# A change to a kernel

A Trainium2 kernel in raw Bass. Each change is traced through the code before it is run; then its result is given, and at the end why.

## The inputs

From the reference program:

~~~python
D_MODEL = 1024
BATCH = 1
SEQ = 256
DEPTH = 2
HEAD_DIM = 64
HEADS_PER_GROUP = 8
DILATION_GROUPS = ((128, 1), (512, 4), (2048, 16))
N_GROUPS = len(DILATION_GROUPS)
N_ATTN_HEADS = N_GROUPS * HEADS_PER_GROUP
QKV_WIDTH = N_ATTN_HEADS * HEAD_DIM
ATTN_OUT = HEADS_PER_GROUP * HEAD_DIM
CONV_WIDTH = D_MODEL
CONV_K = 3
D_FF = ((8 * D_MODEL // 3) + 127) // 128 * 128
IN_WIDTH = 3 * QKV_WIDTH + 3 * CONV_WIDTH + 2 * D_MODEL
NUM_BUCKETS = 32
MAX_DISTANCE = 2048
BLOCK = 128
N_SUB = 3
EPS = 1e-6
NEG_INF = -1e30
MLSTM_INNER = 2 * D_MODEL
MLSTM_HEADS = 4
MLSTM_HEAD_DIM = MLSTM_INNER // MLSTM_HEADS
MLSTM_CONV = 4
QKV_BLOCK = 4
MLSTM_CHUNK = 128
S5_GROUP = 16
S5_GROUPS = D_MODEL // S5_GROUP
S5_STATE = 64
S5_CHUNK = 128
DT_MIN = 0.001
DT_MAX = 0.1
D_FF_2 = 2816
N_EXPERTS = 8
TOP_K = 2
N_EVEN = (DEPTH + 1) // 2
N_ODD = DEPTH // 2
DEEPNORM_ALPHA = (2 * DEPTH) ** 0.25
DEEPNORM_BETA = (8 * DEPTH) ** -0.25
LN_EPS = 1e-5
_drawn_inputs = setup_inputs
def setup_inputs(seed=0):
    out = dict(first_inputs(seed))
    for name, value in second_inputs(seed + 1).items():
        if name != "x":
            out[name + "_2"] = value
    return out
def setup_inputs(seed=0):
    import zlib
    import numpy as np
    out = dict(_drawn_inputs(seed))
    spreads = {}
    factors = {'ada_b_2': 3.736,
     'ln_mix_g_2': 3.49,
     'ln_mix_b_2': 3.45,
     'ln_ffn_g_2': 3.708,
     'ln_ffn_b_2': 3.578,
     'mlstm_conv_b_2': 8.0,
     'mlstm_norm_w_2': 8.0,
     'mlstm_skip_2': 8.0,
     's5_lambda_re_2': 64.0,
     's5_lambda_im_2': 64.0,
     's5_b_re_2': 64.0,
     's5_b_im_2': 62.944,
     's5_c_re_2': 41.848,
     's5_c_im_2': 59.536,
     's5_log_dt_2': 60.096,
     's5_b_glu_2': 8.0}
    for name, (base, spread) in spreads.items():
        noise = np.random.default_rng([zlib.crc32(name.encode()), seed]).standard_normal(out[name].shape)
        drawn = base * np.exp(spread * noise) if base else spread * noise
        out[name] = __import__('jax').numpy.asarray(drawn.astype(out[name].dtype))
    for name, factor in factors.items():
        out[name] = (out[name] * factor).astype(out[name].dtype)
    return out
~~~

## The kernel

This version passes the check below. Parts that the changes do not touch are left out, as marked.

~~~python
from contextlib import ExitStack
import numpy as np
import concourse.bass as bass
from concourse import mybir
F32 = mybir.dt.float32
U32 = mybir.dt.uint32
I32 = mybir.dt.int32
ALU = mybir.AluOpType
ACT = mybir.ActivationFunctionType
AX = mybir.AxisListType.X
P = 128
D = 1024
S = 256
DEPTH = 2
DT = D // P
TT = S // P
FT = 22
HD = 64
HG = 8
# ... lines 20 to 33 left out
NE = 8
# ... lines 35 to 37 left out
ALPHA = (2 * DEPTH) ** 0.25
# ... lines 39 to 45 left out
WIDE = 2 * FT * P
BANKS = 8
# ... lines 48 to 54 stand in the diff
        self.at = []
        for j in range(chunks):
            row = []
            for m in range(groups):
                b = (j * groups + m) % LIN
                row.append((b, self.full[b], self.free[b]))
                self.free[b] += 1
                if m < groups - 1:
                    self.full[b] += 1
            self.at.append(row)
            if j == SLOTS - 1:
# ... lines 66 to 71 stand in the diff
    def counts(self):
        c = {"chunk": self.chunks + self.adas, "of " + self.source: self.chunks, **self.also}
        for b in range(LIN):
            c[f"full{b}"] = self.full[b]
            c[f"free{b}"] = self.free[b]
        if self.adas:
            c["of ada"] = self.adas
        return c
class Rounds:
    def __init__(self, rounds, chunks, depth, source):
        self.rounds, self.depth, self.source = rounds, depth, source
        self.edges = [depth * sum(chunks[:c]) * P for c in range(len(chunks) + 1)]
        self.per_full, self.per_free = [0] * LIN, [0] * LIN
        self.at, n = [], 0
        for groups in chunks:
            row = []
            for m in range(groups):
                b = n % LIN
                row.append((n, b, self.per_full[b], self.per_free[b]))
                self.per_free[b] += 1
                if m < groups - 1:
                    self.per_full[b] += 1
                n += 1
            self.at.append(row)
        self.groups = n
# ... lines 97 to 102 left out
class Sides:
    def __init__(self, edges, source):
        self.source, self.edges, self.parts = source, edges, len(edges) - 1
    def counts(self):
        return {"chunk": 2 * self.parts, "of " + self.source: 2, **{f"free{b}": 1 for b in range(LIN)}}
class Made:
    def __init__(self, chunks):
        self.chunks = chunks
    def counts(self):
        return {"chunk": self.chunks, "free0": 4, "full0": 4, "free2": 4, "full2": 4}
def uses(**banks):
    c = {}
    for name, n in banks.items():
        c[f"full{name[1:]}"] = n
        c[f"free{name[1:]}"] = n
    return c
def with_(counts, **more):
    return {**counts, **more}
def stages():
    up = lambda src, adas=0: Linear(11, 4, 32 * P, src, adas)
    up_rms = lambda src, adas: Linear(11, 4, 32 * P, src, adas, 1, biased=2)
# ... lines 124 to 131 stand in the diff
        "load_x": with_(uses(b0=1, b1=1, b2=1, b3=1), cond_in=16, cond_set=1),
        "bias_rows": uses(b4=1),
        "ada0": Linear(0, 4, 32 * P, "none", adas=4),
# ... lines 135 to 151 left out
    second = {
# ... lines 153 to 158 left out
        "gates": with_(uses(b4=1), gate_rows=1, gate_size=1, gate_logs=1, rows=1),
        "vtok": Linear(1, 8, 16 * P, "m_v_again"),
        "rows_t": with_(uses(b4=1, b5=1, b6=1), floor=1, decays=1),
# ... lines 162 to 176 stand in the diff
        "gather": with_(uses(b4=2, b5=2, b6=2, b7=3), picked=1),
# ... lines 178 to 184 stand in the diff
        self.stage, self.base, self.period = {}, {}, {}
        total = {}
        for part, times in stages():
            start, run = dict(total), dict(total)
            for name, what in part.items():
                self.stage[name] = what
                self.base[name] = dict(run)
                for k, n in (what.counts() if not isinstance(what, dict) else what).items():
                    run[k] = run.get(k, 0) + n
            period = {k: n - start.get(k, 0) for k, n in run.items()}
            if times > 1:
                assert period["chunk"] % SLOTS == 0
            for name in part:
                self.period[name] = period
            total = {k: start.get(k, 0) + n * times for k, n in period.items()}
        self.total = total
class Place:
    def __init__(self, plan, name, rep=0):
        self.name, self.what, self.rep = name, plan.stage[name], rep
        self.base, self.period = plan.base[name], plan.period[name]
    def of(self, signal, k=0, i=0, per=0):
        n = self.base.get(signal, 0) + k
        for reg, step in ((self.rep, self.period.get(signal, 0)), (i, per)):
            if isinstance(reg, int):
                n = n + reg * step
            elif step:
                n = reg * step + n
        return n
# ... lines 213 to 221 left out
def walk(p, loop, main=None, ada=None):
# ... lines 223 to 225 left out
    for pos, (kind, n) in enumerate(lin.order):
# ... lines 227 to 234 left out
def loop_on(eng):
    def loop(times):
        with eng.Fori(0, times) as i:
            yield i
    return loop
def at(i, step, k):
    return i * step + k if not isinstance(i, int) else i * step + k
class Steps:
    def __init__(self, eng, periods):
        self.eng, self.periods = eng, periods
        self.n, self.rounds = 0, []
    def one(self):
        self.n += 1
        return 1
    def count(self, but=0):
        n = self.n - but
        for reg, step in self.rounds:
            n = reg * step + n
        return n
    def loop(self, name, times):
        with self.eng.Fori(0, times) as i:
            start = self.n
            self.rounds.append((i, self.periods.get(name, 1)))
            yield i
            self.rounds.pop()
            self.periods[name] = self.n - start
        self.n = start + self.periods[name] * times
# ... lines 262 to 274 left out
VEC, VECS = vector_columns()
def build(nc, dram, out, periods):
    plan = Plan()
    with ExitStack() as ctx:
        sb = lambda name, shape, dt=F32: ctx.enter_context(nc.sbuf_tensor(name, shape, dt))
        sem = lambda name: ctx.enter_context(nc.semaphore(name))
        psum = ctx.enter_context(nc.psum_tensor("psum", [P, BANKS * 512], F32))
        bank = lambda b: psum[:, b * 512:(b + 1) * 512]
        half = lambda b, k=0: psum[:, b * 512 + k * S:b * 512 + (k + 1) * S]
# ... lines 284 to 286 left out
        work = sb("work", [P, 112 * S])
        vec = sb("vec", [P, VECS])
        ident = sb("ident", [P, P])
        ones = sb("ones", [P, P])
        cond = sb("cond", [P, D])
        lvec = sb("lvec", [P, 6 * DT])
        mod = sb("mod", [P, 6 * DT])
        mod_next = sb("mod_next", [P, 6 * DT])
        ada_acc = sb("ada_acc", [P, 6 * DT])
        mod1 = sb("mod1", [P, 6 * DT])
        gain = sb("gain", [P, DT])
        rms = sb("rms", [P, S])
        skip = sb("skip", [P, DT, 32])
        steps_s5 = sb("steps_s5", [P, NB])
        small = sb("small", [P, 256])
# ... lines 302 to 305 left out
        listed = sb("listed", [P, NE + 1, 2 * TT])
        now = sb("now", [P, 2 * TT])
        count = sb("count", [1, NE], I32)
        def tiles(a, n):
            return work[:, a * S:(a + n) * S].rearrange("p (t s) -> p t s", s=S)
        def flat(a, n):
            return work[:, a * S:(a + n) * S]
        vcol = lambda name, k=0, n=1: vec[:, VEC[name] + k:VEC[name] + k + n]
# ... lines 314 to 320 left out
        bias = flat(104, 8).rearrange("p (h n) -> p h n", h=HG)
# ... lines 322 to 330 left out
        decay = flat(0, 6).rearrange("p (h n) -> p h n", h=MH)
        score = flat(6, 6).rearrange("p (h n) -> p h n", h=MH)
# ... lines 333 to 338 stand in the diff
        tri = extra[:, P:2 * P]
        w_gate_m = [rms[:, :].rearrange("p (k n) -> p k n", n=2 * MH), extra[:, 0:P].rearrange("p (k n) -> p k n", n=2 * MH)]
# ... lines 341 to 355 left out
        quarter = small[:, 208:209]
        y_t = tiles(96, DT)
        s5s = flat(104, 4).rearrange("p (k n) -> p k n", n=ST)
# ... lines 359 to 365 stand in the diff
        y_pos = flat(52, 8).rearrange("p (t n) -> p t n", t=TT)
        w_router = flat(60, 1)[:, 0:DT * NE].rearrange("p (k n) -> p k n", n=NE)
        x_tok = flat(0, 8).rearrange("p (t n) -> p t n", t=TT)
        y_tok = flat(64, 8).rearrange("p (t n) -> p t n", t=TT)
# ... lines 370 to 373 left out
        signal = {k: sem(k.replace(" ", "_")) for k in sorted(plan.total)
                  if k != "chunk" and not k.startswith("of ")}
        bank_free = [signal[f"free{b}"] for b in range(BANKS)]
        bank_full = [signal[f"full{b}"] for b in range(BANKS)]
# ... lines 378 to 386 left out
        y_set_act = sem("y_set_act")
        y_set_dve = sem("y_set_dve")
        stored = sem("stored")
        act_done = sem("act_done")
        dve_done = sem("dve_done")
        pool_done = sem("pool_done")
        block = ctx.enter_context(nc.Block())
        def place(name, rep=0):
            return Place(plan, name, rep)
        def reads(p, b, k=0, i=0, per=0):
            return p.of(f"free{b}", k + 1, i, per)
        def products(p, b, k=0, i=0, per=0):
            return p.of(f"full{b}", k + 1, i, per)
# ... lines 400 to 406 left out
        def round_end(p, c, m, i, after=0):
# ... lines 408 to 416 left out
        def _(sp):
# ... lines 418 to 448 left out
            for part, times in stages():
# ... lines 450 to 456 left out
                elif times > 1:
                    with sp.Fori(0, times) as rep:
                        for n in names:
                            stream(place(n, rep))
# ... lines 461 to 470 stand in the diff
            def chunk_landed(where):
# ... lines 472 to 474 left out
            def close(ins, p, j, m, slot):
# ... lines 476 to 478 left out
                else:
                    ins.then_inc(signal[f"full{b}"], 1)
# ... lines 481 to 511 left out
            def norm(p):
# ... lines 513 to 516 left out
                pe.matmul(half(5), ones[:, :], h[:, DT - 1, :], start=False, stop=True).then_inc(signal["full5"], 1)
            def mean(p):
                pe.wait_ge(bank_free[5], reads(p, 5))
                if "most_x" in p.what:
                    pe.wait_ge(signal["most_x"], p.of("most_x", 1))
# ... lines 522 to 533 stand in the diff
                mean(p)
                if between:
                    between()
                pe.wait_ge(bank_free[6], reads(p, 6))
                for k in range(DT):
                    pe.wait_ge(signal["squares"], p.of("squares", k + 1))
                    mm = pe.matmul(half(6), ones[:, :], h[:, k, :], start=(k == 0), stop=(k == DT - 1))
                mm.then_inc(signal["full6"], 1)
# ... lines 542 to 787 left out
            def states_in(q):
# ... lines 789 to 795 left out
                for n in range(8):
                    f, part = 2 * q + n // 4, n % 4
# ... lines 798 to 806 left out
            def lags_out():
                slot, use = place("s5_v").slot(0)
                pe.wait_ge(bank_free[7], reads(place("s5_k"), 7) + 1)
                for q in range(4):
                    pe.wait_ge(bank_free[YB[q]], reads(p, YB[q]))
                    for n in range(8):
                        f, part = 2 * q + n // 4, n % 4
# ... lines 814 to 835 left out
                sums_out(q)
            linear(place("glu"), lambda k, n: h[:, k, :],
# ... lines 838 to 861 stand in the diff
                pe.transpose(psum[0:NE, 5 * 512 + t * P:5 * 512 + (t + 1) * P],
                             chosen[:, t * NE:(t + 1) * NE], ident[:, :])
            for t in range(TT):
                mm = pe.matmul(psum[0:1, 5 * 512 + S:5 * 512 + S + NE], ones[:, 0:1],
# ... lines 866 to 875 stand in the diff
                columns = ((0, P // 2), (P // 2, P)) if width <= NARROW else ((0, P),)
                with pe.Fori(0, lin.rounds) as i:
                    for c, members in enumerate(lin.at):
# ... lines 879 to 893 left out
            def expert(e, width):
# ... lines 895 to 945 left out
            with pe.Fori(0, NE) as e:
                many = pe.value_load(count[0:1, bass.ds(e, 1)], min_val=0, max_val=S)
                with pe.If(many <= NARROW):
                    expert(e, NARROW)
                with pe.Else():
# ... lines 951 to 959 stand in the diff
                    mm = pe.transpose(bank(b)[:, c:c + P], x[:, f, t * P:(t + 1) * P], ident[:, :])
                    if f % 4 == 3:
                        mm.then_inc(signal[f"full{b}"], 1)
        @block.scalar
        def _(act):
# ... lines 965 to 997 left out
            def norm(p):
# ... lines 999 to 1004 left out
                for k in range(DT):
                    act.wait_ge(signal["scaled"], p.of("scaled", k + 1))
                    act.activation(h[:, k, :], h[:, k, :], ACT.Identity, bias=mod[:, k:k + 1]).then_inc(signal["h"], 1)
            def layer_norm(p):
                for k in range(DT):
# ... lines 1010 to 1015 stand in the diff
                    for t, (a, z) in enumerate(((0, P), (P, P + S))):
                        e = act.activation(logit[:, n, a:z], logit[:, n, a:z], ACT.Exp,
                                           bias=att[:, 1, g, t * HG + n:t * HG + n + 1],
# ... lines 1019 to 1109 left out
            def normalised(n):
                act.wait_ge(signal["mscale"], p.of("mscale", n + 1))
                for t in range(TT):
                    b, c = (2 * n + t) % LIN, t * MH + n
                    act.activation(hn[:, t, n * 512:(n + 1) * 512], bank(b), ACT.Identity, bias=centre[:, c:c + 1],
                                   scale=factor[:, c:c + 1]).then_inc(bank_free[b], 1)
# ... lines 1116 to 1196 left out
            for j in range(4):
                for m in (0, 2):
# ... lines 1199 to 1202 left out
                    act.activation(val2[:, m // 2, :], half(b + 1), ACT.Sigmoid,
                                   bias=vcol("s5_b_glu_2", DT + f)).then_inc(bank_free[b + 1], 1)
            layer_norm(place("ln2"))
            p = place("router")
# ... lines 1207 to 1213 stand in the diff
                p = place("gather", e)
                for f in range(0, DT, 2):
                    b = LIN + f % LIN
                    act.wait_ge(bank_full[b], products(p, b, f // LIN))
                    act.activation(h[:, f, :], half(b), ACT.Copy).then_inc(bank_free[b], 1)
                p = place("upE", e)
                lin = p.what
                with act.Fori(0, lin.rounds // 2) as i:
                    for c, members in enumerate(lin.at):
                        for m, (n, b, _, k) in enumerate(members):
                            act.wait_ge(*round_end(p, c, m, i))
                            act.activation(mid[:, at(i, lin.groups, n), :], half(b), ACT.Silu).then_inc(bank_free[b], 1)
# ... lines 1226 to 1233 left out
            for b in (1, 3):
                act.wait_ge(bank_full[b], products(p, b))
                act.activation(y_tok[:, b // 2, (b % 2) * 512:(b % 2 + 1) * 512], bank(b), ACT.Copy)\
                    .then_inc(y_set_act, 1)
# ... lines 1238 to 1243 stand in the diff
                def chunk(n, i, where):
                    slot, use = where
                    dve.wait_ge(chunk_in[slot], use * 16 + 16)
                    for m in range(4):
                        c = 4 * n + m
                        col = ada_acc[:, c:c + 1] if isinstance(i, int) else ada_acc[:, bass.ds(i * 12 + c, 1)]
# ... lines 1250 to 1313 left out
            def x_so_far(p, f):
                e = dve.tensor_tensor(rms[:, :], x[:, 0, :] if f == 1 else rms[:, :], x[:, f, :], ALU.add)
                if f == DT - 2:
                    e.then_inc(signal["most_x"], 1)
                else:
                    e.then_inc(dve_done, steps.one())
                    dve.wait_ge(dve_done, steps.count())
# ... lines 1321 to 1343 left out
            def scale_x():
                dve.tensor_scalar(x[:, :, :], x[:, :, :], ALPHA, None, ALU.mult).then_inc(dve_done, steps.one())
                dve.wait_ge(dve_done, steps.count())
# ... lines 1347 to 1368 left out
            def modulate(shift, scale):
                for k in range(DT):
                    dve.tensor_scalar(h[:, k, :], x[:, k, :], mod1[:, scale + k:scale + k + 1],
                                      mod[:, shift + k:shift + k + 1], ALU.mult, ALU.add).then_inc(signal["h"], 1)
# ... lines 1373 to 1382 left out
            def take_second(p, a, z):
                for b in range(LIN):
                    dve.wait_ge(bank_free[b], reads(p, b))
                dve.tensor_copy(mod[:, a:z], mod_next[:, a:z]).then_inc(dve_done, steps.one())
                dve.tensor_scalar(mod1[:, a:z], mod_next[:, a:z], 1.0, None, ALU.add).then_inc(dve_done, steps.one())
# ... lines 1388 to 1391 left out
                return cols, (z - a) * DT
            new_shift_scale, gate_cols = mod_next[:, 0:2 * DT], mod[:, 2 * DT:3 * DT]
# ... lines 1394 to 1400 stand in the diff
                dve.tensor_scalar(rms[:, :], half(5), 1.0 / D, None, ALU.mult).then_inc(bank_free[5], 1)
                dve.wait_ge(bank_free[5], reads(p, 5, 0) + 1)
                for k in range(DT):
                    dve.tensor_tensor(x[:, k, :], x[:, k, :], rms[:, :], ALU.subtract).then_inc(signal["mean"], 1)
# ... lines 1405 to 1420 stand in the diff
                for n in range(HG):
                    b = 4 + n % 2
                    dve.wait_ge(bank_full[b], products(p, b, n // 2))
                    dve.scalar_tensor_tensor(logit[:, n, 0:P], bank(b)[:, 0:P], HD ** -0.5,
                                             bias[:, n, P:S], ALU.mult, ALU.add).then_inc(dve_done, steps.one())
                    dve.scalar_tensor_tensor(logit[:, n, P:P + S], bank(b)[:, P:P + S], HD ** -0.5,
                                             bias[:, n, :], ALU.mult, ALU.add).then_inc(bank_free[b], 1)
# ... lines 1428 to 1465 left out
                dve.tensor_tensor(w, mx, over(t[:, 0, :]), ALU.subtract).then_inc(signal["shift"], 1)
# ... lines 1467 to 1701 left out
            for f in range(MT):
                b, u = LIN + (f // 2) % LIN, f // 8
                if f % 2 == 0:
                    dve.wait_ge(bank_full[b], products(p, b, u))
# ... lines 1706 to 1713 left out
            p = place("m_out")
# ... lines 1715 to 1730 stand in the diff
                kr, ki = (s(k).unsqueeze(2).to_broadcast([P, ST, 32]) for k in (k_r, k_i))
                tt(tmp_a, a_i, ki, ALU.mult)
# ... lines 1733 to 1811 left out
            for f in range(DT):
                j, m = f // 2, f % 2
                b = down.what.at[j][m][0]
                if f > 1:
                    for k in range(LIN):
                        dve.wait_ge(bank_free[k], reads(place("ln1"), k) - 2 + (k < f) + (k + 4 < f))
# ... lines 1818 to 1825 left out
                elif f in (2, 3, 4):
                    earlier_inputs(f - 2)
# ... lines 1828 to 1833 stand in the diff
                   s(25).unsqueeze(2).to_broadcast([P, ST, NB]), ALU.mult)
                settled()
                dve.tensor_scalar(near, turn, 1.0, ROUND, ALU.mult, ALU.add).then_inc(dve_done, steps.one())
            def turns_second():
                settled()
# ... lines 1839 to 1850 stand in the diff
                    dve.tensor_copy(us[32 * j:32 * j + 32, f, q, :], by_step[32 * q:32 * q + 32, f, :, j])\
                        .then_inc(signal["us_dve"], 1)
            dve.wait_ge(signal["s5_waves"], place("s5_b").of("s5_waves", 1))
            dve.memset(mags[:, :, 0:1], 0.0).then_inc(dve_done, steps.one())
            dve.wait_ge(bank_full[2], products(place("s5_v"), 2, 3))
            p = sp5
            for q in range(4):
                b = 2 * (q % 2)
                part = lambda a: a[:, 8 * q:8 * q + 8, :]
# ... lines 1860 to 1886 left out
                if q > 1:
                    dve.wait_ge(bank_full[YB[q - 2]], products(p, YB[q - 2]))
# ... lines 1889 to 1895 stand in the diff
                    b, _, k = p.what.at[j][m]
# ... lines 1897 to 1911 stand in the diff
            idx = small[:, 112:128].rearrange("p (t n) -> p t n", t=TT)
# ... lines 1913 to 1920 stand in the diff
            for t in range(TT):
                dve.max_index(index8[:, t, :], top[:, t, :], lg[:, t, :]).then_inc(dve_done, steps.one())
            dve.wait_ge(dve_done, steps.count())
            dve.tensor_copy(idx, index8[:, :, :]).then_inc(dve_done, steps.one())
            dve.tensor_tensor(small[:, 128:130], top[:, :, 1], top[:, :, 0], ALU.subtract).then_inc(signal["top"], 1)
            dve.wait_ge(signal["ratio"], p.of("ratio", 1))
            dve.tensor_scalar(small[:, 130:132], small[:, 128:130], 1.0, None, ALU.add).then_inc(dve_done, steps.one())
            dve.wait_ge(dve_done, steps.count())
            dve.reciprocal(small[:, 132:134], small[:, 130:132]).then_inc(dve_done, steps.one())
            dve.wait_ge(dve_done, steps.count())
            dve.tensor_tensor(small[:, 134:136], small[:, 128:130], small[:, 132:134], ALU.mult).then_inc(dve_done, steps.one())
# ... lines 1932 to 1943 left out
            for t in range(TT):
                e = dve.scalar_tensor_tensor(chosen[:, t * NE:(t + 1) * NE], iota8[:, :], idx[:, t, 0:1], gate2[:, t, :],
                                             ALU.is_equal, ALU.add)
                if t == TT - 1:
                    e.then_inc(signal["gate"], 1)
            dve.wait_ge(bank_full[5], products(p, 5))
            dve.tensor_copy(count[:, :], psum[0:1, 5 * 512 + S:5 * 512 + S + NE]).then_inc(dve_done, steps.one())
            dve.tensor_copy(chosen_t, psum[0:NE, 5 * 512:5 * 512 + S]).then_inc(dve_done, steps.one())
            dve.wait_ge(dve_done, steps.count())
# ... lines 1953 to 1970 stand in the diff
                dve.wait_ge(dve_done, steps.count())
# ... lines 1972 to 1976 left out
                    if t < TT - 1:
                        e_last.then_inc(dve_done, steps.one())
# ... lines 1979 to 1987 stand in the diff
                for f in range(1, DT, 2):
# ... lines 1989 to 1994 stand in the diff
                    for c, members in enumerate(lin.at):
                        for m, (n, b, _, k) in enumerate(members):
                            dve.wait_ge(*round_end(p, c, m, i, lin.rounds // 2))
                            o = mid[:, at(i, lin.groups, n), :]
                            dve.tensor_tensor(o, o, half(b), ALU.mult).then_inc(bank_free[b], 1)
# ... lines 2000 to 2005 left out
                p = place("scatter", e)
# ... lines 2007 to 2019 stand in the diff
                dve.tensor_copy(y_tok[:, b // 2, (b % 2) * 512:(b % 2 + 1) * 512], bank(b))\
                    .then_inc(y_set_dve, 1)
# ... lines 2022 to 2118 left out
        "steps": np.tile(np.arange(1, NB + 1, dtype=np.float32), (P, 1)),
    }
def layout(a):
# ... lines 2122 to 2124 left out
    part = lambda l, n: w_in[l][:, qkv + n * D:qkv + (n + 1) * D]
# ... lines 2126 to 2149 left out
        "m_out": by_tile(a["mlstm_w_out_2"][0], 2),
# ... lines 2151 to 2165 left out
def program(nc, arrays, periods):
    dram = {}
    for name, a in arrays.items():
        dram[name] = nc.dram_tensor(f"in_{name}_dram", a.shape, mybir.dt.from_np(a.dtype),
                                    kind="ExternalInput").ap()
# ... lines 2171 to 2185 left out
~~~

## The check

Each version is built for the chip and then run in the instruction-level simulator with its race detector on. The run must end, and the outputs must be finite and agree with the reference within bounds. A version can fail by a data race, a semaphore race, a deadlock, NaN or inf, wrong values, a read of memory that it has not written, or a refusal by the build. The simulator fills memory that was never written with NaN and refuses most reads of bytes that still belong to an earlier tile.

## Change 1, to the kernel above

~~~diff
--- before.py
+++ after.py
@@ -48,7 +48,7 @@
 LIN = 4
 NARROW = 96
 class Linear:
-    def __init__(self, chunks, groups, width, source, adas=0, head=0, **also):
+    def __init__(self, chunks, groups, width, source, adas=0, head=0, order=None, **also):
         self.chunks, self.groups, self.width, self.source = chunks, groups, width, source
         self.adas, self.also, self.head = adas, also, head
         self.full, self.free = [0] * LIN, [0] * LIN
@@ -66,6 +66,13 @@
                 self.per_full, self.per_free = list(self.full), list(self.free)
         self.order = [("main", 0)] * head + [(kind, n) for j in range(max(chunks, adas))
                                              for kind, n, many in (("ada", j, adas), ("main", j + head, chunks)) if n < many]
+        if order:
+            seen = {"main": 0, "ada": 0}
+            self.order = []
+            for c in order:
+                kind = "main" if c == "m" else "ada"
+                self.order.append((kind, seen[kind]))
+                seen[kind] += 1
         both = bool(chunks and adas)
         self.rounds = (min(chunks - head, adas) if both else max(chunks, adas)) // SLOTS
         self.step = 2 if both else 1
@@ -124,8 +131,7 @@
     down = lambda src: Linear(4, 2, 44 * P, src)
     norm = with_(uses(b5=1), raw=DT, squares=DT, most_squares=1, root=1, scaled=DT, h=DT)
     ln = with_(uses(b5=1, b6=1), mean=DT, squares=DT, root=1, h=DT)
-    ln_after = with_(ln, most_x=1)
-    ln_along = with_(ln, x_summed=DT)
+    ln_fused = with_(ln, most_x=1, scaled=DT)
     logits = with_(uses(b4=4, b5=4), maxima=1, probs=HG, bias_in=16)
     mix = uses(b4=2, b5=2, b6=3, b7=3)
     prologue = {
@@ -162,15 +168,15 @@
         "scores": uses(b0=1, b1=1, b2=1, b3=1),
         "numer": with_(uses(b0=2, b1=2, b2=2, b3=2, b7=1), mvar=MH, mroot=MH, mscale=MH),
         "h_t": with_(uses(b4=2, b5=2, b6=2, b7=2), mh=MT),
-        "m_out": Linear(4, 2, 32 * P, "m_out", 4, 1), "ln0": ln_after,
+        "m_out": Linear(4, 2, 32 * P, "m_out", 4, order="mamamaam"), "ln0": ln_fused,
         "up3": up("up_3", 12), "down3": down("down_3"),
         "s5_b": {"s5_dt": 1, "s5_turns": 1, "s5_trig": 1, "s5_lags": 1, "s5_consts": 1, "s5_tables": 1, "s5_waves": 1},
-        "ln1": ln_after,
+        "ln1": with_(ln, most_x=1),
         "s5_v": Made(3),
         "s5_k": uses(b4=1, b7=1),
         "s5": with_(uses(b0=2, b4=1, b5=1, b6=1, b7=1), free2=2, us_act=12, us_dve=20, states=4, gelu=4),
-        "glu": Linear(4, 4, 32 * P, "glu"), "ln2": ln_along,
-        "router": with_(uses(b4=2, b5=1), top=1, ratio=1, gate=1, picked=1),
+        "glu": Linear(4, 4, 32 * P, "glu"), "ln2": with_(ln_fused, x_last=1),
+        "router": with_(uses(b4=3, b5=1), top=1, ratio=1, gate=1, picked=1),
         "tokens": uses(b0=1, b1=1, b2=1, b3=1),
     }
     expert = {
@@ -178,7 +184,7 @@
         "upE": Rounds(4, (4, 4, 3), DT, "up_e"), "downE": Sides((0, 8, 15, 22), "down_e"),
         "scatter": uses(b4=2, b5=2, b6=2, b7=2),
     }
-    epilogue = {"ln3": ln_along, "store": uses(b0=1, b1=1, b2=1, b3=1)}
+    epilogue = {"ln3": with_(ln, scaled=DT), "store": uses(b0=1, b1=1, b2=1, b3=1)}
     return [(prologue, 1), (layer, DEPTH), (second, 1), (expert, NE), (epilogue, 1)]
 class Plan:
     def __init__(self):
@@ -333,6 +339,8 @@
         row = lambda k: h[0:MH, k, :]
         hn = flat(80, MT).rearrange("p (t n) -> p t n", t=TT)
         mh = tiles(0, MT)
+        ln_scale, ln_shift = small[:, 232:240], small[:, 240:248]
+        x_scale, x_shift = lvec[:, 0:DT], lvec[:, DT:2 * DT]
         var_m, factor, centre = small[:, 56:64], small[:, 216:224], small[:, 224:232]
         by_head = lambda a: a.rearrange("p (t n) -> p t n", n=MH)
         extra = skip.rearrange("p f c -> p (f c)")
@@ -359,7 +367,8 @@
         val2 = tiles(110, 2)
         sel, sel_gate = tiles(24, TT), tiles(26, TT)
         gate_sel = tiles(28, TT)
-        acc = tiles(36, DT)
+        logits_t = work[0:NE, 36 * S:37 * S]
+        ranks_listed = work[0:NE, 37 * S:38 * S]
         chosen = small[:, 152:152 + TT * NE]
         chosen_t, ranks_t = work[0:NE, 30 * S:31 * S], work[0:NE, 31 * S:32 * S]
         h_tok = flat(44, 8).rearrange("p (t n) -> p t n", t=TT)
@@ -461,10 +470,11 @@
                 else:
                     for n in names:
                         stream(place(n))
-            sp.wait_ge(y_set_act, 2)
-            sp.wait_ge(y_set_dve, 2)
-            sp.dma_start(out.rearrange("b (t p) d -> p (b t) d", p=P), y_tok).then_inc(stored, 16)
-            sp.wait_ge(stored, 16)
+            for part, (done, col) in enumerate(((y_set_dve, 0), (y_set_act, 512))):
+                sp.wait_ge(done, 2)
+                sp.dma_start(out.rearrange("b (t p) d -> p (b t) d", p=P)[:, :, col:col + 512],
+                             y_tok[:, :, col:col + 512]).then_inc(stored, 16)
+            sp.wait_ge(stored, 32)
         @block.tensor
         def _(pe):
             loop = loop_on(pe)
@@ -522,12 +532,13 @@
                     pe.matmul(half(5), ones[:, :], rms[:, :], start=True, stop=False)
                     for b in range(LIN):
                         pe.wait_ge(bank_free[b], reads(p, b))
+                    if "x_last" in p.what:
+                        pe.wait_ge(signal["x_last"], p.of("x_last", 1))
                     pe.matmul(half(5), ones[:, :], x[:, DT - 1, :], start=False, stop=True).then_inc(signal["full5"], 1)
                 else:
-                    for b in range(LIN):
-                        pe.wait_ge(bank_free[b], reads(p, b))
                     for k in range(DT):
-                        pe.wait_ge(signal["x_summed"], p.of("x_summed", k + 1))
+                        b = LIN + k % LIN
+                        pe.wait_ge(bank_free[b], reads(p, b) - 1 + k // LIN)
                         mm = pe.matmul(half(5), ones[:, :], x[:, k, :], start=(k == 0), stop=(k == DT - 1))
                     mm.then_inc(signal["full5"], 1)
             def layer_norm(p, between=None):
@@ -838,24 +849,28 @@
                    reads_k=lambda k: (signal["gelu"], place("s5").of("gelu", k // 2 + 1)))
             layer_norm(place("ln2"))
             p = place("router")
-            pe.wait_ge(signal["h"], place("ln2").of("h", DT))
             pe.wait_ge(route_in, 32)
             pe.wait_ge(bank_free[4], reads(p, 4))
+            for k in range(DT):
+                pe.wait_ge(signal["h"], place("ln2").of("h", k + 1))
+                mm = pe.matmul(psum[0:NE, 4 * 512:4 * 512 + S], w_router[:, k, :], h[:, k, :],
+                               start=(k == 0), stop=(k == DT - 1))
+            mm.then_inc(signal["full4"], 1)
+            def tokens_out(b):
+                p = place("tokens")
+                pe.wait_ge(bank_free[b], reads(p, b))
+                for n in range(4):
+                    f, t = (b % 2) * 4 + n, b // 2
+                    mm = pe.transpose(bank(b)[:, n * P:(n + 1) * P], h[:, f, t * P:(t + 1) * P], ident[:, :])
+                mm.then_inc(signal[f"full{b}"], 1)
+            tokens_out(0)
+            pe.wait_ge(bank_free[4], reads(p, 4, 1))
             for t in range(TT):
-                for k in range(DT):
-                    mm = pe.matmul(psum[:, 4 * 512 + t * NE:4 * 512 + (t + 1) * NE], h[:, k, t * P:(t + 1) * P],
-                                   w_router[:, k, :], start=(k == 0), stop=(k == DT - 1))
+                mm = pe.transpose(psum[:, 4 * 512 + t * NE:4 * 512 + (t + 1) * NE], logits_t[:, t * P:(t + 1) * P],
+                                  ident[0:NE, 0:NE])
             mm.then_inc(signal["full4"], 1)
-            p = place("tokens")
-            for t in range(TT):
-                for f in range(DT):
-                    b, c = 2 * t + f // 4, (f % 4) * P
-                    if f % 4 == 0:
-                        pe.wait_ge(bank_free[b], reads(p, b))
-                    mm = pe.transpose(bank(b)[:, c:c + P], h[:, f, t * P:(t + 1) * P], ident[:, :])
-                    if f % 4 == 3:
-                        mm.then_inc(signal[f"full{b}"], 1)
-            p = place("router")
+            for b in range(1, LIN):
+                tokens_out(b)
             pe.wait_ge(signal["gate"], p.of("gate", 1))
             pe.wait_ge(bank_free[5], reads(p, 5))
             for t in range(TT):
@@ -866,10 +881,10 @@
                                chosen[:, t * NE:(t + 1) * NE], start=(t == 0), stop=(t == TT - 1))
             mm.then_inc(signal["full5"], 1)
             pe.wait_ge(bank_free[5], reads(p, 5, 0) + 1)
-            pe.wait_ge(bank_free[4], reads(p, 4, 1))
+            pe.wait_ge(bank_free[4], reads(p, 4, 2))
             for t in range(TT):
                 mm = pe.transpose(psum[:, 4 * 512 + t * NE:4 * 512 + (t + 1) * NE],
-                                  rms[0:NE, t * P:(t + 1) * P], ident[0:NE, 0:NE])
+                                  ranks_listed[:, t * P:(t + 1) * P], ident[0:NE, 0:NE])
             mm.then_inc(signal["full4"], 1)
             def up_rounds(p, gp, width):
                 lin = p.what
@@ -951,9 +966,9 @@
                     expert(e, S)
             layer_norm(place("ln3"))
             p = place("store")
-            pe.wait_ge(signal["h"], place("ln3").of("h", DT))
-            for t in range(TT):
-                for f in range(DT):
+            for f in range(DT):
+                pe.wait_ge(signal["h"], place("ln3").of("h", f + 1))
+                for t in range(TT):
                     b, c = 2 * t + f // 4, (f % 4) * P
                     if f % 4 == 0:
                         pe.wait_ge(bank_free[b], reads(p, b))
@@ -1010,6 +1025,13 @@
                     act.wait_ge(signal["mean"], p.of("mean", k + 1))
                     act.activation(h[:, k, :], x[:, k, :], ACT.Square).then_inc(signal["squares"], 1)
                 root(p, 6)
+                if "scaled" not in p.what:
+                    return
+                for k in range(DT):
+                    act.wait_ge(signal["scaled"], p.of("scaled", k + 1))
+                    o = x[:, k, :] if p.name == "ln3" else h[:, k, :]
+                    added = vcol("ln_ffn_b_2", DT + k) if p.name == "ln3" else ln_shift[:, k:k + 1]
+                    act.activation(o, o, ACT.Identity, bias=added).then_inc(signal["h"], 1)
             def exps(p, g):
                 act.wait_ge(signal["maxima"], p.of("maxima", 1))
                 for n in range(HG):
@@ -1207,7 +1229,7 @@
             act.wait_ge(signal["top"], p.of("top", 1))
             act.activation(small[:, 128:130], small[:, 128:130], ACT.Exp).then_inc(signal["ratio"], 1)
             p = place("tokens")
-            for b in (1, 3):
+            for b in range(LIN):
                 act.wait_ge(bank_full[b], products(p, b))
                 act.activation(h_tok[:, b // 2, (b % 2) * 512:(b % 2 + 1) * 512], bank(b), ACT.Copy).then_inc(bank_free[b], 1)
             for e in steps.loop("expert", NE):
@@ -1238,6 +1260,8 @@
         @block.vector
         def _(dve):
             steps = Steps(dve, periods["dve"])
+            def tt(o, a, b, op):
+                dve.tensor_tensor(o, a, b, op).then_inc(dve_done, steps.one())
             def loop(p):
                 return lambda times: steps.loop(f"{p.name} chunks", times)
             def ada_sums(p):
@@ -1394,7 +1418,14 @@
             def halve_gate():
                 dve.tensor_scalar(gate_cols, gate_cols, 0.5, None, ALU.mult).then_inc(dve_done, steps.one())
                 dve.wait_ge(dve_done, steps.count())
-            def layer_norm(p, g, b, meanwhile=(None, None)):
+            def ln_columns(g, b, shift, scale):
+                tt(ln_scale, g, mod1[:, scale:scale + DT], ALU.mult)
+                tt(ln_shift, b, mod1[:, scale:scale + DT], ALU.mult)
+                dve.tensor_scalar(x_scale, g, ALPHA, None, ALU.mult).then_inc(dve_done, steps.one())
+                dve.tensor_scalar(x_shift, b, ALPHA, None, ALU.mult).then_inc(dve_done, steps.one())
+                dve.wait_ge(dve_done, steps.count())
+                tt(ln_shift, ln_shift, mod[:, shift:shift + DT], ALU.add)
+            def layer_norm(p, meanwhile=(None, None)):
                 if meanwhile[0]:
                     meanwhile[0]()
                 dve.wait_ge(bank_full[5], products(p, 5))
@@ -1405,16 +1436,18 @@
                 if meanwhile[1]:
                     meanwhile[1]()
                 mean_square(p, 6, LN_EPS)
+            def scaled(p, o, g):
+                dve.wait_ge(signal["mean"], p.of("mean", DT))
                 for k in range(DT):
-                    dve.scalar_tensor_tensor(x[:, k, :], x[:, k, :], g[:, k:k + 1], rms[:, :],
+                    dve.scalar_tensor_tensor(o[:, k, :], x[:, k, :], g[:, k:k + 1], rms[:, :],
+                                             ALU.mult, ALU.mult).then_inc(signal["scaled"], 1)
+            def x_after():
+                for k in range(DT):
+                    dve.scalar_tensor_tensor(x[:, k, :], x[:, k, :], x_scale[:, k:k + 1], rms[:, :],
                                              ALU.mult, ALU.mult).then_inc(dve_done, steps.one())
                 dve.wait_ge(dve_done, steps.count())
                 for k in range(DT):
-                    e = dve.tensor_scalar(x[:, k, :], x[:, k, :], b[:, k:k + 1], None, ALU.add)
-                    if p.name == "ln3":
-                        e.then_inc(signal["h"], 1)
-                    else:
-                        e.then_inc(dve_done, steps.one())
+                    dve.tensor_scalar(x[:, k, :], x[:, k, :], x_shift[:, k:k + 1], None, ALU.add).then_inc(dve_done, steps.one())
                 dve.wait_ge(dve_done, steps.count())
             def logits(p, g):
                 dve.wait_ge(signal["bias_in"], p.of("bias_in", 16))
@@ -1715,16 +1748,15 @@
             walk(p, loop(p), add_chunk(p, mod1[:, 2 * DT:3 * DT], place("ln0")), ada_sums(p))
             ada_next(p, (mod_next[:, 4 * DT:6 * DT], vec[:, rest + 2 * DT:rest + 4 * DT], 2 * DT))
             take_second(place("ln0"), 4 * DT, 6 * DT)
-            layer_norm(place("ln0"), vcol("ln_mix_g_2", 0, DT), vcol("ln_mix_b_2", 0, DT))
-            modulate(3 * DT, 4 * DT)
+            ln_columns(vcol("ln_mix_g_2", 0, DT), vcol("ln_mix_b_2", 0, DT), 3 * DT, 4 * DT)
+            layer_norm(place("ln0"))
+            scaled(place("ln0"), h, ln_scale)
+            x_after()
             gated(place("up3"), act2, mid, ada_sums(place("up3")))
             ada_next(place("up3"), (mod_next[:, :], vcol("ada_b_2", 6 * DT, 6 * DT), 6 * DT))
-            scale_x()
             p = place("s5_b")
             s = lambda k: s5s[:, k, :]
             lr, li = vcol("s5_lambda_re_2", 0, ST), vcol("s5_lambda_im_2", 0, ST)
-            def tt(o, a, b, op):
-                dve.tensor_tensor(o, a, b, op).then_inc(dve_done, steps.one())
             def settled():
                 dve.wait_ge(dve_done, steps.count())
             def times(out_r, out_i, a_r, a_i, k_r, k_i, first, second):
@@ -1828,6 +1860,7 @@
                     if f == 4:
                         dve.sem_inc(signal["s5_consts"], 1)
             take_second(place("ln1"), 0, 6 * DT)
+            ln_columns(vcol("ln_ffn_g_2", 0, DT), vcol("ln_ffn_b_2", 0, DT), 0, DT)
             def turns_first():
                 dve.wait_ge(bank_full[7], products(place("s5_k"), 7))
                 tt(turn, steps_s5[:, :].unsqueeze(1).to_broadcast([P, ST, NB]),
@@ -1839,12 +1872,15 @@
                 dve.tensor_scalar(near, near, -ROUND, None, ALU.add).then_inc(dve_done, steps.one())
                 settled()
                 dve.tensor_tensor(turn, turn, near, ALU.subtract).then_inc(signal["s5_tables"], 1)
-            layer_norm(place("ln1"), vcol("ln_ffn_g_2", 0, DT), vcol("ln_ffn_b_2", 0, DT), (turns_first, turns_second))
+            layer_norm(place("ln1"), (turns_first, turns_second))
             sp5 = place("s5")
             for half_of in range(2):
                 for k in range(4 * half_of, 4 * half_of + 4):
-                    dve.tensor_scalar(h[:, k, :], x[:, k, :], mod1[:, DT + k:DT + k + 1], mod[:, k:k + 1],
-                                      ALU.mult, ALU.add).then_inc(signal["h"], 1)
+                    dve.scalar_tensor_tensor(h[:, k, :], x[:, k, :], ln_scale[:, k:k + 1], rms[:, :],
+                                             ALU.mult, ALU.mult).then_inc(dve_done, steps.one())
+                dve.wait_ge(dve_done, steps.count())
+                for k in range(4 * half_of, 4 * half_of + 4):
+                    dve.tensor_scalar(h[:, k, :], h[:, k, :], ln_shift[:, k:k + 1], None, ALU.add).then_inc(signal["h"], 1)
                 f = slice(4 * half_of, 4 * half_of + 4)
                 dve.wait_ge(signal["h"], place("ln1").of("h", 4 * half_of + 4))
                 for j, q in ((0, 0), (0, 1), (0, 2), (0, 3), (1, 0), (1, 1), (1, 2), (1, 3), (2, 0), (2, 1)):
@@ -1889,7 +1925,8 @@
                 tt(xs[q % 2][0], pr[0], pr[1], ALU.subtract)
                 dve.tensor_tensor(xs[q % 2][1], pr[2], pr[3], ALU.add).then_inc(signal["states"], 1)
                 dve.wait_ge(signal["states"], p.of("states", q + 1))
-            scale_x()
+            x_after()
+            ln_columns(vcol("ln_mix_g_2", DT, DT), vcol("ln_mix_b_2", DT, DT), 3 * DT, 4 * DT)
             p = place("glu")
             for j in range(4):
                 for m in (0, 2):
@@ -1897,15 +1934,20 @@
                     f = 2 * j + m // 2
                     dve.wait_ge(*group_end(p, j, m, 0, p.slot(j)))
                     dve.wait_ge(bank_free[b + 1], reads(p, b + 1, p.what.at[j][m + 1][2]) + 1)
+                    if f > 1:
+                        x_so_far(place("ln2"), f - 1)
                     dve.scalar_tensor_tensor(y_t[:, f, :], half(b), vcol("s5_b_glu_2", f),
                                              val2[:, m // 2, :], ALU.add, ALU.mult).then_inc(bank_free[b], 1)
-            for b in range(LIN):
-                dve.wait_ge(bank_free[b], reads(place("ln2"), b))
-            for f in range(DT):
-                dve.scalar_tensor_tensor(x[:, f, :], y_t[:, f, :], mod1[:, 2 * DT + f:2 * DT + f + 1],
-                                         x[:, f, :], ALU.mult, ALU.add).then_inc(signal["x_summed"], 1)
-            layer_norm(place("ln2"), vcol("ln_mix_g_2", DT, DT), vcol("ln_mix_b_2", DT, DT))
-            modulate(3 * DT, 4 * DT)
+                    dve.wait_ge(bank_free[b], reads(p, b, k) + 1)
+                    e = dve.scalar_tensor_tensor(x[:, f, :], y_t[:, f, :], mod1[:, 2 * DT + f:2 * DT + f + 1],
+                                                 x[:, f, :], ALU.mult, ALU.add)
+                    if f < DT - 1:
+                        e.then_inc(dve_done, steps.one())
+                        dve.wait_ge(dve_done, steps.count())
+                    else:
+                        e.then_inc(signal["x_last"], 1)
+            layer_norm(place("ln2"))
+            scaled(place("ln2"), h, ln_scale)
             p = place("router")
             lg = small[:, 80:96].rearrange("p (t n) -> p t n", t=TT)
             top = small[:, 96:112].rearrange("p (t n) -> p t n", t=TT)
@@ -1913,8 +1955,10 @@
             gate = small[:, 64:80].rearrange("p (t n) -> p t n", t=TT)
             gate2 = small[:, 136:152].rearrange("p (t n) -> p t n", t=TT)
             dve.wait_ge(bank_full[4], products(p, 4))
+            dve.tensor_copy(logits_t, psum[0:NE, 4 * 512:4 * 512 + S]).then_inc(bank_free[4], 1)
+            dve.wait_ge(bank_full[4], products(p, 4, 1))
             dve.tensor_copy(small[:, 80:96], psum[:, 4 * 512:4 * 512 + 16]).then_inc(bank_free[4], 1)
-            dve.wait_ge(bank_free[4], reads(p, 4, 0) + 1)
+            dve.wait_ge(bank_free[4], reads(p, 4, 1) + 1)
             for t in range(TT):
                 dve.max(top[:, t, :], lg[:, t, :]).then_inc(dve_done, steps.one())
             dve.wait_ge(dve_done, steps.count())
@@ -1953,18 +1997,14 @@
             dve.tensor_tensor_scan(ranks_t, ones[0:NE, 0:1].to_broadcast([NE, S]), chosen_t, 0.0,
                                    ALU.mult, ALU.add).then_inc(dve_done, steps.one())
             dve.wait_ge(dve_done, steps.count())
-            dve.tensor_tensor(rms[0:NE, :], ranks_t, chosen_t, ALU.mult).then_inc(bank_free[5], 1)
-            p = place("tokens")
-            for b in (0, 2):
-                dve.wait_ge(bank_full[b], products(p, b))
-                dve.tensor_copy(h_tok[:, b // 2, (b % 2) * 512:(b % 2 + 1) * 512], bank(b)).then_inc(bank_free[b], 1)
+            dve.tensor_tensor(ranks_listed, ranks_t, chosen_t, ALU.mult).then_inc(bank_free[5], 1)
             dve.memset(listed[:, NE, :], 0.0).then_inc(dve_done, steps.one())
+            dve.tensor_copy(listed[:, 0:NE, TT:2 * TT], gate.rearrange("p t e -> p e t")).then_inc(dve_done, steps.one())
             p = place("router")
-            dve.wait_ge(bank_full[4], products(p, 4, 1))
+            dve.wait_ge(bank_full[4], products(p, 4, 2))
             by_token = psum[:, 4 * 512:4 * 512 + TT * NE].rearrange("p (t e) -> p e t", t=TT)
-            dve.tensor_copy(listed[:, 0:NE, TT:2 * TT], gate.rearrange("p t e -> p e t")).then_inc(dve_done, steps.one())
             dve.tensor_copy(listed[:, 0:NE, 0:TT], by_token).then_inc(bank_free[4], 1)
-            dve.wait_ge(bank_free[4], reads(p, 4, 1) + 1)
+            dve.wait_ge(bank_free[4], reads(p, 4, 2) + 1)
             def pick(e):
                 dve.wait_ge(dve_done, steps.count())
                 dve.tensor_copy(now[:, :], listed[:, e, :]).then_inc(dve_done, steps.one())
@@ -1979,9 +2019,7 @@
                 dve.wait_ge(dve_done, steps.count())
                 e_last.then_inc(signal["picked"], 1)
             pick(0)
-            dve.memset(acc[:, :, :], 0.0).then_inc(dve_done, steps.one())
-            scale_x()
-            for e in steps.loop("expert", NE):
+            def one_expert(e, between=None):
                 p = place("gather", e)
                 dve.wait_ge(bank_full[7], products(p, 7, 0))
                 dve.tensor_copy(gate_sel[:, :, :], bank(7)).then_inc(bank_free[7], 1)
@@ -1989,6 +2027,8 @@
                     b, use = gathered(f)
                     dve.wait_ge(bank_full[b], products(p, b, use))
                     dve.tensor_copy(h[:, f, :], half(b)).then_inc(bank_free[b], 1)
+                if between:
+                    between()
                 p = place("upE", e)
                 lin = p.what
                 for i in steps.loop("upE rounds", lin.rounds // 2):
@@ -2007,13 +2047,13 @@
                 for f in range(DT):
                     b = LIN + f % LIN
                     dve.wait_ge(bank_full[b], products(p, b, f // LIN))
-                    dve.tensor_tensor(acc[:, f, :], acc[:, f, :], half(b), ALU.add).then_inc(bank_free[b], 1)
-            for b in range(LIN, BANKS):
-                dve.wait_ge(bank_free[b], reads(place("ln3"), b))
-            for f in range(DT):
-                dve.scalar_tensor_tensor(x[:, f, :], acc[:, f, :], mod1[:, 5 * DT + f:5 * DT + f + 1],
-                                         x[:, f, :], ALU.mult, ALU.add).then_inc(signal["x_summed"], 1)
-            layer_norm(place("ln3"), vcol("ln_ffn_g_2", DT, DT), vcol("ln_ffn_b_2", DT, DT))
+                    dve.scalar_tensor_tensor(x[:, f, :], half(b), mod1[:, 5 * DT + f:5 * DT + f + 1],
+                                             x[:, f, :], ALU.mult, ALU.add).then_inc(bank_free[b], 1)
+            one_expert(0, x_after)
+            for e in steps.loop("expert", NE - 1):
+                one_expert(at(e, 1, 1))
+            layer_norm(place("ln3"))
+            scaled(place("ln3"), x, vcol("ln_ffn_g_2", DT, DT))
             p = place("store")
             for b in (0, 2):
                 dve.wait_ge(bank_full[b], products(p, b))
~~~

### Trace

1. Hunks in order.
- `Linear` gains `order=`. `m_out` goes from head 1 to head 0 with "mamamaam".
- Plan: `ln_fused` (`most_x`, `scaled`) for ln0 and ln2, ln2 adds `x_last`, ln3 has `scaled`, ln1 keeps `most_x`. Router `b4` goes from 2 to 3 uses, and `x_summed` is gone.
- Views: `ln_scale`/`ln_shift` in `small[:, 232:248]`, `x_scale`/`x_shift` in `lvec`, `logits_t` at work tile 36, `ranks_listed` at 37; `acc` removed.
- sp: two output DMAs, `stored` reaches 32.
- PE: `mean`, transposed router logits, `tokens_out`, ranks transpose, store order.
- ACT: bias tail of `layer_norm`, and all four token copies.
- DVE: `ln_columns`, `scaled`, `x_after`, s5 modulation, glu running sum, router copies, direct expert accumulation in `x`, expert 0 peeled.

2. `m_out` order. The loop gives main0, ada0, main1, ada1, main2, ada2, ada3, main3: four of each, as declared. Does `rounds` change meaning? It was min(3, 4)//SLOTS and is now min(4, 4)//SLOTS. SLOTS and most of `walk` are left out; the printed part enumerates `lin.order`, and `slot` is called elsewhere with a chunk position. Ada chunks touch `ada_acc` and main chunks touch banks, so swapping the last two is harmless if every queue walks the same list. This stays a small residual.

3. Algebra. Old: x' = x·g·rms + b, h = x'·mod1 + mod, then x' scaled by ALPHA. New: `ln_scale` = g·mod1, and `ln_shift` = b·mod1 + mod, its final add issued after `dve.wait_ge(dve_done, steps.count())`. `x_scale` = ALPHA·g and `x_shift` = ALPHA·b. The shift and scale columns are 3DT, 4DT for ln0 and ln2, and 0, DT for ln1, as before. ln3 has plain g and b with no ALPHA, as before. Values agree.

4. `ln_columns` reads `mod`/`mod1` just after `take_second`. Is the write settled? The lines after its second `then_inc` are left out, so this is undecided. At ln2 `x_after` ends in a wait, so that call is safe.

5. ACT reads `ln_shift` in ln0 and ln2. In ln2, `if f < DT - 1` with `dve.wait_ge(dve_done, steps.count())` settles the last add long before `scaled` counts up. In ln0 `layer_norm`'s printed `dve.wait_ge(bank_free[5], reads(p, 5, 0) + 1)` settles it; DVE is a strict FIFO per the Trainium skill's TensorE page, so ACT's wait on `scaled`, incremented by later DVE instructions, covers the add as well. The old code used `rms` directly after `mean_square`, which needs such waits there.

6. `scaled` overwrites h, which PE reads as squares. DVE has passed bank 6's product inside `mean_square`, and the last matmul of that group follows all reads. ACT then waits `scaled` k+1 before touching tile k and increments `h` DT times, equal to the plan. In ln1 ACT returns because `scaled` is absent, and DVE makes the DT increments of `h` itself: 4 + 4.

7. s5 modulation. The first loop writes h tiles 0..3, then waits `steps.count()`, then adds the shift and increments `h`. RAW closed. `x_after` later needs ln1's `rms` and `x` intact. The first printed overwrite of `rms` is `x_so_far` with f = 1, issued at glu f = 2, after `x_after`'s closing wait. Hidden s5 lines could reuse `rms`, but nothing printed does.

8. glu loop. f=0: y_t is written, `bank_free[b]` is incremented, and the wait `reads(p, b, k) + 1` is exactly that increment, so y_t is settled; x[0] is then updated and waited. f=2: `x_so_far(.., 1)` gives rms = x0 + x1, x1 settled at f=1. f=4 adds x3. f=7: `x_so_far(.., 6)` hits DT-2 and raises `most_x`; x[7] raises `x_last`. PE multiplies rms after `most_x`, then waits `x_last` for x[7]. All eight tiles are counted once. Could DVE overwrite rms before PE reads it? Its next write waits `bank_full[5]`, raised by the final matmul. Closed.

9. Router. PE writes psum[0:8, 256 columns], stationary [128, 8], moving [128, 256]: 1 KiB per partition, inside one bank. With base B, PE waits B+1. DVE copies to `logits_t` and frees to B+2, which is what `reads(p, 4, 1)` asks before the two transposes of [8, 128] with an 8×8 identity. DVE copies 16 columns, freeing to B+3, and waits `reads(p, 4, 1) + 1` = B+3. The third group waits B+3 and ends at B+4. Three fulls, three frees, matching `b4=3`. PSUM reads are on DVE and outputs are fp32. Tiles 36 and 37 lay under `acc`, whose memset came only after the router; an earlier tenant with a pending reader there is not shown, and `chosen_t` (30), `ranks_t` (31), `h_tok` (44..51), `w_router` (60) are clear of them.

10. Tokens. Bank 0 carries f 0..3, t=0; bank 1 f 4..7, t=0; banks 2 and 3 t=1: the old mapping. ACT takes all four, one free each. Does a cycle form? DVE waits `ratio`, ACT raises it before its token copies after `top`, and `top` needs only the second bank-4 group, issued after `tokens_out(0)`, whose bank was freed in glu. No cycle. The removed DVE copies only fed `h_tok`; readers wait on the same counts as before, now raised by ACT.

11. `ranks_listed` is written with `bank_free[5]` +1, and PE waits `reads(p, 5, 0) + 1` before transposing. Moving it off `rms` matters because `x_after` reads ln2's rms in expert 0. The gate copy into `listed` moves up, but `gate` was settled by the waits before it, and `pick(0)` waits the step count.

12. Experts. Trip 0 uses e = 0; the loop runs 7 trips with e = 1..7 through `at(e, 1, 1)`, a register expression that `Place.of` multiplies by the period. `x_after` runs between gather and up of expert 0, before the first scatter add, so x is ALPHA-scaled once. Each scatter is x += half·mod1[5DT+f], which sums to the old result. One PSUM input and one SBUF tensor is legal. x tile f in the next expert: PE waits the free raised by the previous add before refilling that bank, and DVE waits its full. RAW chained.

13. ln3 mean. `mean` first waits `reads(p, 5)` = base+1, so scatter's second use of bank 5 is freed before `start`. For k=0..3 the wait is base, the free after scatter f=k; for k=4..7 it is base+1, after f=k. Right tile each time. ACT's in-place bias on x comes after `scaled`; PE store waits `h` f+1. Interleaving t fills banks 0 and 2 then 1 and 3, each raised full at f%4 == 3. These transposes accumulate nothing, so interleaving banks is harmless.

14. Store DMAs. DVE fills columns 0:512 from banks 0 and 2, ACT 512:1024 from 1 and 3, as `(b % 2) * 512` says; each DMA waits its own engine's 2. `stored` is only waited at 32, the total, so mixed completion is harmless.

15. Weighing. No printed line yields a fault. Riskiest new access: ln2's `rms` kept until expert 0's `x_after`, supported by the move to `ranks_listed`; next the `take_second` to `ln_columns` read and the `small`/`lvec` columns, whose other users are left out. In printed code the glu sum is closed by `x_last` and the ln3 mean by the bank-free counts. The forecast is a pass, with the remainder on a hidden overlap or missing settle.

Verdict before the run: it passes the check (chance of passing: 77 in 100).

### Result

The version failed with a data race.

~~~text
RaceCondition: Single-core race (core 0)
READ(work) without proper synchronization with prior op WRITE(work) which is Activation instruction #709, but this READ is only synchronized with Activation instructions through #708.
Prior Instruction I-7881 : ACT Activation wait:S[full0]>=154 out=[dt.float32@work_set+11264:[[28672, 128], [1, 512]]] in=[dt.float32@psum_set:[[4096, 128], [1, 512]], 0, 1, 0] func=ActivationFunctionType.Copy  update:S[free0]++1
Current Instruction I-5822 :  PE Matmult wait:S[free4]>=R[PE_tmp_5819] out=[dt.float32@psum_set+2048:[[4096, 128], [1, 96]]] in=[dt.float32@work_set+6144:[[28672, 128], [1, 96]], dt.float32@work_set+11264:[[28672, 128], [1, 128]]] start_tensor_calc=True stop_tensor_calc=False tile_size=(128, 128) tile_position=(0, 0) 
~~~

## Trying a fix

The read is PE's: its second operand, `work+11264`, is tile 44 (44 x 256), the start of `h_tok`, and its output `psum+2048` is bank 4, 96 columns wide, so this is the first gather product of `expert(e, NARROW)`. The unordered write is ACT's #709, which copies bank 0 into `h_tok` and updates `free0`. Before the change DVE made that copy ahead of `pick(0)`; the change's `for b in range(LIN)` on ACT took it over. PE has issued the transposes, but its wait on `free4` does not count the `free0` update, and likely a left-out wait on DVE covered the old copy. PE must wait for the token copies themselves. Bank 2 moved likewise. Waiting for all four frees once, before the expert loop, covers both widths and keeps the copies on ACT.

~~~diff
--- before.py
+++ after.py
@@ -959,4 +959,6 @@
                                        start=(n == 0), stop=(n == lists - 1))
                     mm.then_inc(bank_full[b], 1)
+            for b in range(LIN):
+                pe.wait_ge(bank_free[b], reads(place("tokens"), b) + 1)
             with pe.Fori(0, NE) as e:
                 many = pe.value_load(count[0:1, bass.ds(e, 1)], min_val=0, max_val=S)
~~~

With free count B+1 before a token transpose, ACT's copy raises it to B+2, exactly `reads(place("tokens"), b) + 1`, so all of `h_tok` has landed before any gather. No cycle arises: the four transposes precede the wait and ACT needs nothing later from PE. Later increments of these banks follow PE products issued after the wait. The remaining risk is a second fault hidden in the peeled expert, the accumulation in `x` or the ln3 and store counts; those recount correctly in the printed code. Chance of passing: 85 in 100.

The patched version passed the check.

The pass confirms that the missing order was the only fault the check shows in this version; the patched version was not run on a chip. The wait is a real edge, so it cures the race. It may hold the first gather for banks 1 and 3, likely ordered already for f 4 to 7. "PE must wait" is too strong: DVE could wait before `pick(0)`. "The four transposes" are four groups of four, sixteen in all.

## Why change 1 failed

The rule, from the Trainium skill's overview, is that engines run independently and meet only through semaphores. What protected banks 0 and 2 before was likely DVE's queue position: their copies preceded `pick(0)`, and `picked`, raised later by DVE, could carry them to the gather. `ratio` is raised before ACT's token copies and cannot. A chip has no edge here either, so stale `h_tok` could be read; whether DVE's long chain usually hides this is not run.

The trace in hindsight. Step 10 went wrong: "readers wait on the same counts as before, now raised by ACT". No printed line made the gather wait on the token frees of banks 0 to 3. The gather's own waits are in left-out lines; the message shows that none of them ordered ACT #709. The assumption was that an unchanged count kept its reader, when the old protection was DVE's program position.

Banks 1 and 3 were already copied by ACT in the passing kernel. Their columns serve f 4 to 7, and gather bank 4 is reused at f = 4 only after ACT's `h[:, f, :]` copy of f = 0, queued behind the token copies. That likely protected them; f 0 to 3 need banks 0 and 2 earlier.

Step 15 therefore ranked the wrong access as riskiest, and its "No printed line yields a fault" and forecast of a pass were wrong: the printed hunk that moves the token copies removes the protection. Step 9's bank 4 counts recount correctly. The patched version keeps the rest of the change and passes, which bears out the counts of steps 12 to 14 as a whole but tests no hunk alone.

To carry over. When a copy moves from one engine to another, find the consumer's actual wait and check that it orders the new engine's instruction. An edge that covered the copy by its place in the old engine's queue does not move with it, even if every semaphore total stays equal.
